# A change to a kernel

A Trainium2 kernel in raw Bass. Each change is traced through the code before it is run; then its result is given, and at the end why.

## The inputs

From the reference program:

~~~python
D_MODEL = 1024
BATCH = 1
SEQ = 256
DEPTH = 2
BRANCH_WIDTH = D_MODEL // 2
N_BRANCHES = 4
ATT_HEADS = 8
ATT_KV_HEADS = 2
ATT_HEAD_DIM = BRANCH_WIDTH // ATT_HEADS
ROT_DIM = ATT_HEAD_DIM // 4
ROPE_THETA = 500000.0
IDX_HEADS = 4
IDX_HEAD_DIM = 64
INDEX_TOPK = 256
Q_BLOCK = 128
RWKV_HEAD = 64
RWKV_HEADS = BRANCH_WIDTH // RWKV_HEAD
RWKV_DECAY_LORA = 32
RWKV_A_LORA = 32
RWKV_GATE_LORA = 96
RWKV_GN_EPS = 64e-5
POOL_WINDOWS = (2, 4, 8, 16)
POOL_GROUPS = len(POOL_WINDOWS)
POOL_GROUP_DIM = BRANCH_WIDTH // POOL_GROUPS
RET_HEADS = 8
RET_KEY_DIM = BRANCH_WIDTH // 2 // RET_HEADS
RET_VALUE_DIM = BRANCH_WIDTH // RET_HEADS
RET_CHUNK = 128
RET_THETA = 10000.0
RET_GN_EPS = 1e-6
D_FF = 4 * D_MODEL
NORM_EPS = 1e-5
A_COLS = (ATT_HEADS * ATT_HEAD_DIM, ATT_KV_HEADS * ATT_HEAD_DIM, ATT_KV_HEADS * ATT_HEAD_DIM,
          IDX_HEADS * IDX_HEAD_DIM, IDX_HEAD_DIM, IDX_HEADS)
C_COLS = (BRANCH_WIDTH,)
N_A = sum(A_COLS)
N_B = sum(B_COLS)
N_C = sum(C_COLS)
def setup_inputs(seed=0):
    out = dict(first_inputs(seed))
    for name, value in second_inputs(seed + 1).items():
        if name != "x":
            out[name + "_2"] = value
    return out
def setup_inputs(seed=0):
    import zlib
    import numpy as np
    out = dict(_drawn_inputs(seed))
    spreads = {}
    factors = {'rwkv_w2': 2.946,
     'rwkv_a0': 2.865,
     'rwkv_k_k': 2.706,
     'norm_mix_2': 6.007,
     'norm_ffn_2': 4.68,
     'gdn_a_log_2': 3.624,
     'gdn_o_norm_2': 8.0,
     'mla_q_norm_2': 8.0,
     'mla_kv_norm_2': 8.0,
     'final_norm_2': 2.958}
    for name, (base, spread) in spreads.items():
        noise = np.random.default_rng([zlib.crc32(name.encode()), seed]).standard_normal(out[name].shape)
        drawn = base * np.exp(spread * noise) if base else spread * noise
        out[name] = jnp.asarray(drawn.astype(out[name].dtype))
    for name, factor in factors.items():
        out[name] = (out[name] * factor).astype(out[name].dtype)
    return out
~~~

## The kernel

This version passes the check below. Parts that the changes do not touch are left out, as marked.

~~~python
from collections import defaultdict
from contextlib import ExitStack
from itertools import islice
import numpy as np
import concourse.bass as bass
from concourse import mybir
F32 = mybir.dt.float32
F32R = mybir.dt.float32r
U32 = mybir.dt.uint32
I32 = mybir.dt.int32
ALU = mybir.AluOpType
ACT = mybir.ActivationFunctionType
AX = mybir.AxisListType
P = 128
S = 256
TT = S // P
D = 1024
KD = D // P
DEPTH = 2
# ... lines 20 to 27 left out
NKEY = 128
PH, PK = 8, 16
EARLY, EARLY_ROUTER = 32, 24
STAGING = 4
FULL_AT = {1: 0, 2: 1, 3: 2, 5: 3, 6: 4, 7: 5}
FULL = 96
RING = 8
BANKS = 3
# ... lines 36 to 54 left out
    for base in range(0, P, period):
# ... lines 56 to 125 left out
def positive(n):
    return not isinstance(n, int) or n > 0
def two_stacks(nc, io, out):
    ctx = ExitStack()
    with ctx:
        sems = {}
        def sem(name):
            if name not in sems:
                sems[name] = ctx.enter_context(nc.semaphore(name))
            return sems[name]
# ... lines 136 to 140 left out
        def rounded(name, over, first, shape):
            t = nc.alloc_sbuf_tensor_at(name, shape, F32R, offset=address[over] + 4 * first)
            return t[(slice(None),) * len(shape)]
        arena = sb("arena", [P, 32768])
        ring = sb("ring", [P, RING, 1024])
        xT = sb("xT", [P, KD, S])
        hT = sb("hT", [P, KD, S])
# ... lines 148 to 153 left out
        mod = sb("mod", [P, DEPTH, MOD])
        cond = sb("cond", [P, 8])
        small = sb("small", [P, 128])
        early_g = vec[:, 0:2, :].rearrange("p a b -> p (a b)")
        gelu = tab[:, 0, :, :]
        w_high, w_low = rounded("w_high", "wT", 0, [P, 2, S]), rounded("w_low", "tab", 0, [P, 2, S])
# ... lines 160 to 166 stand in the diff
            return cst[:, at:at + n]
        def area(at, *dims):
            n = int(np.prod(dims))
# ... lines 170 to 181 left out
        def vcol(tile, rows, name, j=0):
            return vec[:, tile, rows[name][0] + j:rows[name][0] + j + 1]
        units = []
        tiles = {}
        stage_units = {}
        def unit_of(src, rows, k, n, dup=1):
            return [(rows, k, n * d, n, src, n * dup) for d in range(dup)]
# ... lines 189 to 193 left out
        for l in range(DEPTH):
            w = io["w_in"][l]
# ... lines 196 to 200 left out
            for name, src, r in (("w2", "rwkv_w2", 32), ("a2", "rwkv_a2", 32), ("g2", "rwkv_g2", 96)):
                for j in range(4):
                    tile((name, l, j), [unit_of(io[src][l, :, P * j:P * j + P].rearrange("(k p) n -> p k n", p=r),
# ... lines 204 to 374 left out
        RHS = uT[:, 0, 512:1024].rearrange("p (a b) -> p a b", b=P)
# ... lines 376 to 450 left out
        gates = arena[:, :].rearrange("p (t e) -> p t e", e=NKEY)
        one_d = uT[:, 0, :].rearrange("p (b t e) -> p b t e", b=2, t=4)
        one_p = uT[:, 1, :].rearrange("p (b t e) -> p b t e", b=2, t=4)
        moe_t = area(0, TT, D)
        out_t = area(0, TT, D)
# ... lines 456 to 497 left out
            out += [(qi_t[:, j, :], ("qi", l, j), "rot_att") for j in range(2)]
            return out + [(ki_t[:, 0, :], ("ki", l), "rot_att")]
        def ret_rope(l):
# ... lines 501 to 506 stand in the diff
            return ring[:, 4, (n % STAGING) * S:(n % STAGING) * S + S]
        def beside_conv():
            return [("z", j) for j in range(4)] + [(name, j) for name in ("mq", "mk", "mv") for j in range(4)]
# ... lines 510 to 514 left out
        def dsa_jobs():
            out = []
            for i in range(TT):
                for h in range(8):
                    r, g, q, ns = slice(64 * (h % 2), 64 * (h % 2) + 64), h // 4, slice(i * P, i * P + P), P * (i + 1)
                    out.append(dict(scores=[(q_t[r, h // 2, q], k_t[r, g, 0:ns])], ns=ns, scale=64 ** -0.5,
                                    bias=selbias[:, i, 0:ns], values=[v_t[:, g, t, :] for t in range(i + 1)],
                                    rows=r, dest=oA[r, h // 2, q]))
# ... lines 523 to 525 left out
        def moba_jobs():
            out = []
            for h in range(4):
                for i in range(TT):
                    q, ns = slice(i * P, i * P + P), P * (i + 1)
                    out.append(dict(scores=[(mq_t[:, h, q], mk_t[:, h, 0:ns])], ns=ns, scale=128 ** -0.5,
                                    bias=causal_bias(i), values=[mv_t[:, h, t, :] for t in range(i + 1)],
                                    rows=slice(0, P), dest=mix_t[:, 4 + h, q]))
# ... lines 534 to 543 left out
        def mla_jobs():
            out = []
            for h in range(8):
                for i in range(TT):
                    q, ns = slice(i * P, i * P + P), P * (i + 1)
                    out.append(dict(scores=[(qn_t[:, h, q], kn_t[:, h, 0:ns]), (qr_t[:, h // 2, q], kr2_t[:, h % 2, 0:ns])],
                                    ns=ns, scale=192 ** -0.5, bias=causal_bias(i),
                                    values=[lv_t[:, h, t, :] for t in range(i + 1)],
                                    rows=slice(0, P), dest=mix_t[:, h, q], projected=[("kn", h), ("lv", h)]))
            return out
        SETUP = DEPTH * (12 + len(SHIFTED) + 3) + 7
# ... lines 555 to 569 left out
        def vector_rows(eng, i, spec, name, src):
            at, n = spec[name]
            eng.dma_start(rows_in[at:at + n, i, 0:src.shape[-1]], src).then_inc(sem("setup_in"), 16)
        def matrix(src):
            return src.rearrange("(a b) -> a b", b=P)
        def layer_rows(eng, l):
# ... lines 576 to 579 left out
            for name, c0, n in SHIFTED:
                src = io["rwkv_mu"][l:l + 1, c0:c0 + n]
# ... lines 582 to 594 left out
        def _(eng):
# ... lines 596 to 602 left out
            def stream(label, moving, tokens=False, width=S):
# ... lines 604 to 608 left out
                for u in range(count):
                    m = use(label)
                    rows, k, _, _, _, w = units[m][0]
# ... lines 612 to 621 left out
                    ins.then_inc(sem("unit_done"), 1)
            def stream_split(label, high, low, ready=(None, None)):
# ... lines 624 to 627 left out
                for u in range(count):
# ... lines 629 to 633 left out
                    for part, (w, x) in enumerate(((wl, high), (wh, low), (wh, high))):
                        for i in range(k):
                            if part < 2 and ready[part]:
                                eng.wait_ge(sem(ready[part]), pe.next(ready[part]))
# ... lines 638 to 640 left out
                    ins.then_inc(sem("unit_done"), 1)
# ... lines 642 to 646 left out
                tile_ready("h_ready", KD * (norms[0] - 1) + i + 1)
# ... lines 648 to 677 left out
            def raw_tiles(labels, raw, width, square_in):
                base = KD * raws[0]
                raws[0] += 1
                for a, label in enumerate(labels):
# ... lines 682 to 693 left out
                    ins.then_inc(sem("unit_done"), 1)
            def raw_columns(labels, raw, bank):
# ... lines 696 to 704 left out
                for k in range(KD):
                    square_sum(square, k, KD, bank)
                    tile_ready("raw_ready", base + k + 1)
                    for b, wv in views:
                        ins = eng.matmul(PB[b][:, 0:S + 1], wv[:, k, :], raw[:, k, :], start=(k == 0), stop=(k == KD - 1))
                        if k == KD - 1:
                            ins.then_inc(sem("unit_done"), 1)
# ... lines 712 to 967 left out
            def experts(l):
# ... lines 969 to 971 left out
                for j in range(4):
# ... lines 973 to 976 left out
                    for a in range(4):
                        ins = eng.transpose(PB[t % BANKS][:, a * P:a * P + P], slot_view(m, P, 4, P)[:, a, :], C("ident"))
                    ins.then_inc(sem("unit_done"), 1)
# ... lines 980 to 997 left out
                for tt in range(TT):
                    for i in range(3):
                        ins = eng.transpose(PB[i][:, tt * P:tt * P + P], pick_t[:, i, tt, :], C("ident"))
                ins.then_inc(sem("pickT_mm"), 1)
# ... lines 1002 to 1019 stand in the diff
                base = 64 * l
                def group(n):
                    b = n % 2
                    eng.wait_ge(sem("one_rows"), n + (1 + base))
# ... lines 1024 to 1029 left out
                    ins.then_inc(sem("gate_mm"), 1)
                for n in range(EARLY_ROUTER, EARLY):
                    for k in range(KD):
                        group(8 * (n - EARLY_ROUTER) + k)
                        early_score(l, n, k)
                        if n + 1 < EARLY:
                            early_turn(l, n + 1, k)
# ... lines 1037 to 1051 stand in the diff
                    if positive(i * 6 + (f + fbase - 1)):
                        eng.wait_ge(sem("gelu_done"), i * 6 + (f + fbase - 1))
                    products = [(part, moving, k) for part, moving in ((1, h_high), (0, h_low), (0, h_high)) for k in range(KD)]
                    for n, (part, moving, k) in enumerate(products):
                        ins = eng.matmul(PB[6 + b][:, 0:S], u_parts[:, part, k * P:k * P + P], moving[:, k, :],
                                         start=(n == 0), stop=(n == len(products) - 1))
                    ins.then_inc(sem("exp_mm"), 1)
                def combine(i, j, first=False, last=False):
                    b = j % 2
                    eng.wait_ge(sem("wL_ready"), i * 8 + (j + 1 + base))
                    for q in range(2):
# ... lines 1063 to 1066 left out
                            ps = PB[2 * tt + q][:, :]
                            eng.matmul(ps, w_low[:, b, t], v_high[:, d], start=first, stop=False)
                            eng.matmul(ps, w_high[:, b, t], v_low[:, j % 4, d], start=False, stop=False)
                            ins = eng.matmul(ps, w_high[:, b, t], v_high[:, d], start=False, stop=last)
# ... lines 1071 to 1078 stand in the diff
                            combine(i, j - 1, first=isinstance(i, int) and i == 0 and j == 1)
                eng.wait_ge(sem("h_split"), l + 1)
                eight(0)
                with eng.Fori(1, 15) as i:
                    eight(i)
                eight(15)
                combine(15, 7, last=True)
                for k in range(KD):
                    if k % 4 == 0:
                        eng.wait_ge(sem("experts0_ev"), pe.next("experts0_ev"))
                        eng.wait_ge(sem("experts1_ev"), pe.next("experts1_ev"))
                    for tt in range(TT):
                        ins = eng.transpose(PB[4 + k // 2][:, (k % 2) * S + tt * P:(k % 2) * S + tt * P + P],
                                            moe_t[:, tt, k * P:k * P + P], C("ident"))
                    if k % 2:
                        ins.then_inc(sem("moe_mm"), 1)
            def gdn(l, fill):
# ... lines 1096 to 1111 left out
                for b in range(8):
                    ins = eng.transpose(PB[6 + b // 4][:, (b % 4) * P:(b % 4) * P + P], gcols[:, b, :], C("ident"))
# ... lines 1114 to 1116 left out
                for b in range(8):
# ... lines 1118 to 1124 left out
                    eng.transpose(ps[:, S:384], gk[:, h, q], C("ident"))
                    eng.transpose(ps[:, 384:512], gv[:, h, q], C("ident")).then_inc(sem("gdn_products"), 1)
                    if b in GDN_TOKENS:
                        projects(1)
                for b in range(8):
# ... lines 1130 to 1134 left out
                    eng.transpose(ps[:, P:S], qk_t[:, b, :], C("ident")).then_inc(sem("gdn_products"), 1)
# ... lines 1136 to 1202 left out
            def mix_ended(bank, wv):
                for i in range(4):
                    ins = eng.matmul(PB[bank][:, 0:S], wv[:, i, :], mix_t[:, i, :], start=False, stop=(i == 3))
                ins.then_inc(sem("unit_done"), 1)
# ... lines 1207 to 1301 left out
        def _(eng):
            act = Counts()
            copied = [0]
            def evac(label, dest, func=ACT.Copy, **kw):
# ... lines 1306 to 1308 left out
                eng.wait_ge(sem("unit_done"), last_unit(label))
                src = PB[t % BANKS][0:n, 0:S]
                if len(dest.shape) == 3:
                    n = dest.shape[2]
                    src = PB[t % BANKS][:, 0:S].rearrange("p (a b) -> p a b", b=P)[:, :, 0:n]
                if dest.shape[-1] == 1:
                    src = PB[t % BANKS][:, 0:1]
                if dest.shape[-1] == 512:
                    src = PB[t % BANKS][:, :]
# ... lines 1318 to 1338 left out
                    eng.activation(hT[:, k, :], hT[:, k, :], ACT.Identity, bias=mod[:, l, at:at + 1]).then_inc(sem("h_ready"), 1)
# ... lines 1340 to 1374 left out
            def attention_parts(jobs, moba=False):
# ... lines 1376 to 1380 left out
                def columns(j):
# ... lines 1382 to 1385 left out
                    eng.activation(probsT[:, j % 2, 0:job["ns"]], turn_bank(j, moba)[:, 0:job["ns"]],
                                   ACT.Copy).then_inc(sem("pT_ready"), 1)
                def outputs(j):
                    job = jobs[j]
                    eng.wait_ge(sem("pv_mm"), act.next("pv_mm"))
                    eng.activation(job["dest"], turn_bank(j, moba)[job["rows"], 256:384],
                                   ACT.Copy).then_inc(sem("pv_out"), 1)
# ... lines 1393 to 1405 left out
            def inverse(blocks, fill=iter(())):
                for n in range(5):
                    for g in range(blocks // 4):
                        eng.wait_ge(sem("sq_mm"), act.next("sq_mm"))
                        if n < 4:
                            eng.activation(MS[:, 4 * g:4 * g + 4, :].rearrange("p a b -> p (a b)"), PB[4 + 2 * g][:, :],
                                           ACT.Copy).then_inc(sem("sq_ev"), 1)
# ... lines 1413 to 1436 left out
            def retention(l, fill):
                for h in range(8):
                    r = slice(64 * (h % 2), 64 * (h % 2) + 64)
                    eng.wait_ge(sem("ret_out_mm"), act.next("ret_out_mm"))
                    eng.activation(oD[r, h // 2, :], PB[4 + h % 2][r, 0:S], ACT.Copy).then_inc(sem("ret_out_ev"), 1)
# ... lines 1442 to 1444 left out
            def rwkv(l, fill):
                for half in range(2):
                    for label in islice(fill, FILL_PLACED[half]):
                        projected(label)
                    for b in range(8):
                        eng.wait_ge(sem("block_mm"), act.next("block_mm"))
                        eng.activation(TOK[:, b, :, :].rearrange("p a b -> p (a b)"), PB[5 + 2 * (b % 2)][:, 0:384],
                                       ACT.Copy).then_inc(sem("tok_ev"), 1)
                    inverse(8, fill)
                    for c in range(2):
# ... lines 1455 to 1457 left out
                        eng.activation(US.rearrange("p a b -> p (a b)"), PB[5][:, :], ACT.Copy).then_inc(sem("u_ev"), 1)
# ... lines 1459 to 1472 left out
            def rounded_hidden(norm, high):
                for k in range(KD):
                    eng.wait_ge(sem("h_ready"), KD * norm + k + 1)
                    eng.activation(high[:, k, :], hT[:, k, :], ACT.Copy).then_inc(sem("hidden_high"), 1)
            high_made = [0]
            def weights_high(label, ahead=HIGH - 1):
                end = min(split_end(label) + ahead, split_end(last_in_parts(label)))
                for q in range(high_made[0], end):
# ... lines 1481 to 1483 left out
                    if q >= HIGH:
                        eng.wait_ge(sem("unit_done"), split_units[q - HIGH] + 1)
                    eng.activation(high_of(n)[:, 0:size], ring[:, n % RING, 0:size],
                                   ACT.Copy).then_inc(sem("weight_high"), 1)
# ... lines 1488 to 1506 left out
            def gdn(fill):
# ... lines 1508 to 1552 left out
                for b in range(8):
                    eng.wait_ge(sem("uw_mm"), act.next("uw_mm"))
                    eng.activation(uw_t[:, b, :], PB[4 + b % 4][:, 0:S], ACT.Copy).then_inc(sem("uw_ev"), 1)
                exps, columns, outputs = attention_parts(moba_jobs(), moba=True)
                for c in range(4):
# ... lines 1558 to 1563 left out
                    ins = eng.activation(mix_t[:, 0:4, CH * c:CH * c + CH],
                                         PB[5][:, 0:S].rearrange("p (a b) -> p a b", b=CH), ACT.Copy)
# ... lines 1566 to 1577 left out
            def experts(l):
# ... lines 1579 to 1586 left out
                for tt in range(TT):
                    for b in range(4):
                        eng.wait_ge(sem("key_mm"), act.next("key_mm"))
                        eng.activation(key_t[:, tt, 4 * b:4 * b + 4, :].rearrange("p a b -> p (a b)"), PB[4 + b][:, :],
                                       ACT.Copy).then_inc(sem("key_ev"), 1)
                for q in range(2):
                    early_columns(l, 0, q)
                for n in range(EARLY_ROUTER):
                    for q in range(2):
                        early_columns(l, n + 1, q)
                    early_gelu(l, n)
                    if n == EARLY_ROUTER - 4:
                        eng.wait_ge(sem("gate_logits"), act.next("gate_logits"))
                        eng.activation(cv, cv, ACT.Exp).then_inc(sem("gate_exp"), 1)
                eng.wait_ge(sem("pickT_mm"), act.next("pickT_mm"))
                for i in range(3):
# ... lines 1603 to 1609 stand in the diff
                    eng.wait_ge(sem("exp_mm"), n - 1 + NKEY * l)
                eng.activation(early_uT(n, 4 * q, 4 * q + 4), PB[4 + q][:, :], ACT.Copy).then_inc(sem("uH_ready"), 1)
            def early_gelu(l, n):
                eng.wait_ge(sem("exp_mm"), n + 1 + NKEY * l)
                if n >= STAGING:
                    eng.wait_ge(sem(f"e_stored{n % STAGING}"), 16 * (n // STAGING + EARLY // STAGING * l))
                eng.activation(staging(n), PB[6 + n % 2][:, 0:S], ACT.Gelu).then_inc(sem("gelu_done"), 1)
            def gate_matrices(l):
                base = 64 * l
                for n in range(EARLY_ROUTER, EARLY):
                    for k in range(KD):
                        g = 8 * (n - EARLY_ROUTER) + k
                        eng.wait_ge(sem("gate_mm"), g + (1 + base))
                        eng.activation(arena[:, g * 512:g * 512 + 512], PB[g % 2][:, :], ACT.Copy).then_inc(sem("gate_ev"), 1)
                        if k % 4 == 3 and n + 1 < EARLY:
                            early_columns(l, n + 1, k // 4)
                    early_gelu(l, n)
            def expert_tiles(l):
                base, fbase = NKEY * l, NKEY * l + EARLY
                def u_high(i, f):
                    if positive(i * 6 + (f + fbase)):
                        eng.wait_ge(sem("exp_mm"), i * 6 + (f + fbase))
                    for q in range(2):
                        d = slice(q * 512, q * 512 + 512)
                        eng.wait_ge(sem("u_turned"), i * 12 + (2 * f + 2 * fbase + q + 1))
                        eng.activation(u_parts[:, 0, d], PB[4 + q][:, :], ACT.Copy).then_inc(sem("uH_ready"), 1)
                def activate(i, j):
                    b = j % 2
                    if j in FULL_AT:
                        eng.wait_ge(sem("exp_mm"), i * 6 + (FULL_AT[j] + 1 + fbase))
                    if positive(i * 16 + (2 * j - 2 + 2 * base)):
                        eng.wait_ge(sem("v_free"), i * 16 + (2 * j - 2 + 2 * base))
                    if j in FULL_AT:
                        eng.activation(gelu[:, b, :], PB[6 + FULL_AT[j] % 2][:, 0:S], ACT.Gelu).then_inc(sem("gelu_done"), 1)
                    eng.wait_ge(sem("weighed"), i * 8 + (j + 1 + base))
                    eng.activation(w_high[:, b, :], gelu[:, b, :], ACT.Copy).then_inc(sem("wH_ready"), 1)
                    eng.wait_ge(sem(f"v_full{j % 4}"), i * 32 + (16 * (j // 4 + 1) + 512 * l))
                    for q in range(2):
                        d = slice(q * 512, q * 512 + 512)
                        if positive(i * 16 + (2 * j + q - 1 + 2 * base)):
                            eng.wait_ge(sem("v_free"), i * 16 + (2 * j + q - 1 + 2 * base))
                        eng.activation(v_high[:, d], ring[:, 2 + j % 4, d], ACT.Copy).then_inc(sem("vH_ready"), 1)
                def eight(i):
                    for j in range(8):
                        if j + 1 in FULL_AT:
                            u_high(i, FULL_AT[j + 1])
                        activate(i, j)
                eight(0)
                with eng.Fori(1, 15) as i:
                    eight(i)
                eight(15)
                eng.wait_ge(sem("v_free"), 2 * (base + NKEY))
                for q in range(2):
                    eng.activation(moe_t[:, 0, q * 512:q * 512 + 512], PB[q][:, :], ACT.Copy).then_inc(sem("experts0_ev"), 1)
# ... lines 1664 to 1669 left out
            eng.activation(vec[:, :, :].rearrange("p a b -> p (a b)"), PB[6][:, :], ACT.Copy).then_inc(sem("vec_ready"), 1)
            for l in range(DEPTH):
# ... lines 1672 to 1703 left out
                for j in range(DFF // P):
# ... lines 1705 to 1714 left out
                    eng.activation(up_high[:, j, :], up_t[:, j, :], ACT.Copy).then_inc(sem("up_high"), 1)
# ... lines 1716 to 1755 left out
            for q in range(2):
                eng.wait_ge(sem("out_mm"), act.next("out_mm"))
                eng.activation(out_t[:, 0, q * 512:q * 512 + 512], PB[q][:, :], ACT.Copy).then_inc(sem("out_ready"), 1)
        @block.gpsimd
        def _(eng):
# ... lines 1761 to 1777 left out
            def load_mod(l, i):
# ... lines 1779 to 1781 left out
                eng.dma_start(mod_w[0][:, i % 2, :], io["mod_w_2"][layer][P * k:P * k + P, 1024 * g:1024 * g + 1024]).then_inc(
                    sem(f"mod_in{i % 2}"), 16)
            def means(l):
                n = S + 16
                for g in range(4):
                    copied_out(("pc", l, g))
                    src = pc_t[:, g, :]
                    for k in range(g + 1):
                        dst = (pool_a, pool_b)[k % 2][:, 0, :]
                        lo, d = 2 ** (k + 1) - 1, 2 ** k
                        tt_(dst[:, lo:n], src[:, lo:n], src[:, lo - d:n - d], ALU.add).then_inc(sem("pool_step"), 1)
                        eng.wait_ge(sem("pool_step"), pool.next("pool_step"))
                        src = dst
                    x = pc_t[:, g, 16:n]
                    ts_(pooled[:, g, :], src[:, 16:n], 2.0 ** -(g + 1), None, ALU.mult).then_inc(sem("pool_step"), 1)
                    eng.wait_ge(sem("pool_step"), pool.next("pool_step"))
                    tt_(pooled[:, g, :], pooled[:, g, :], x, ALU.subtract).then_inc(sem("pool_step"), 1)
                    eng.wait_ge(sem("pool_step"), pool.next("pool_step"))
                    first = C("pool_first")[:, 16 * g:16 * g + 16]
                    tt_(pooled[:, g, 0:16], src[:, 16:32], first, ALU.mult).then_inc(sem("pool_step"), 1)
# ... lines 1802 to 1806 left out
            def gate_rows(l):
                base = 64 * l
                eng.wait_ge(sem("pickT_ev"), l + 1)
                for n in range(64):
                    b = n % 2
                    if n >= 2:
                        eng.wait_ge(sem("pool_rows"), n - 1 + base)
                        eng.wait_ge(sem("gate_mm"), n - 1 + base)
# ... lines 1815 to 1818 left out
            for l in range(DEPTH):
                eng.wait_ge(sem("h_ready"), KD * (2 * l + 1))
# ... lines 1821 to 1826 left out
                eng.dma_start(decay_t, io["decay"].rearrange("p (a b) -> p a b", b=384)).then_inc(sem("decay_in"), 16)
                for b in (2, 0, 3):
                    gated(l, b)
            eng.wait_ge(sem("h_ready"), 5 * KD)
            for i, name in enumerate(("gdn_a_log_2", "gdn_dt_bias_2")):
                eng.dma_start(ab_t[:, 0, 4 * i:4 * i + 4], io[name].to_broadcast([P, 4])).then_inc(sem("decay_in"), 16)
            for l in range(DEPTH):
                gate_rows(l)
        @block.sync
        def _(eng):
            sp = Counts()
            def table(dst, src):
                eng.dma_start(dst, src).then_inc(sem("tables_in"), 16)
            loaded = [0]
            def load_mod(l, i):
# ... lines 1842 to 1846 left out
                eng.dma_start(mod_w[1][:, i % 2, :], io["mod_w_2"][layer][P * k:P * k + P, 1024 * g:1024 * g + 1024]).then_inc(
                    sem(f"mod_full{i % 2}"), 16)
            def load_units(end):
                for n in range(loaded[0], end):
                    l, q = mlp_at.get(n, (0, 0))
# ... lines 1852 to 1856 left out
                    if n - RING + 1 > 0:
                        eng.wait_ge(sem("unit_done"), n - RING + 1)
                    for rows, k, at, width, src, total in units[n]:
                        eng.dma_start(slot_view(n, rows, k, total)[:, :, at:at + width], src).then_inc(
                            sem(f"w_full{n % RING}"), 16)
                loaded[0] = max(loaded[0], end)
            def early_loads(l):
                def store(n):
                    eng.wait_ge(sem("gelu_done"), n + 1 + NKEY * l)
# ... lines 1866 to 1871 stand in the diff
                    eng.dma_start(ring[:, n % 2, :], io["peer_u_2"][l][e * P:e * P + P, :]).then_inc(sem(f"u_full{n % 2}"), 16)
                    if n >= 4:
                        store(n - 4)
                store(EARLY - 4)
                store(EARLY - 3)
                for f in range(2):
                    eng.wait_ge(sem("u_turned"), 2 * (EARLY - 1 + f) + 2 * NKEY * l)
                    u_load(l, 0, f + 1, f)
                store(EARLY - 2)
# ... lines 1881 to 1887 stand in the diff
            def load_experts(l):
                base, fbase = NKEY * l, NKEY * l + EARLY
                def eight(i):
                    start = isinstance(i, int) and i == 0
                    for j in range(8):
                        if j in FULL_AT:
                            if not (start and j <= 2):
                                eng.wait_ge(sem("u_turned"), i * 12 + (2 * FULL_AT[j] - 2 + 2 * fbase))
                                u_load(l, i, j, FULL_AT[j])
                        else:
                            if positive(i * 8 + (j - 3 + base)):
                                eng.wait_ge(sem("weighed"), i * 8 + (j - 3 + base))
                            if start and j == 0:
                                for b in range(STAGING):
                                    eng.wait_ge(sem(f"e_stored{b}"), 16 * (EARLY // STAGING) * (l + 1))
                            eng.dma_start(early_g, early_d[rows_from(i, j // 4, 2), :]).then_inc(sem("early_full"), 16)
                        if positive(i * 16 + (2 * j - 6 + 2 * base)):
                            eng.wait_ge(sem("v_free"), i * 16 + (2 * j - 6 + 2 * base))
                        eng.dma_start(ring[:, 2 + j % 4, :], io["peer_v_2"][l][rows_from(i, j), :]).then_inc(
                            sem(f"v_full{j % 4}"), 16)
                early_loads(l)
                eng.wait_ge(sem("exp_mm"), NKEY * l + EARLY)
# ... lines 1910 to 1912 left out
                eng.wait_ge(sem("u_turned"), 2 * NKEY * (l + 1))
                eng.wait_ge(sem("v_free"), 2 * NKEY * (l + 1))
            eng.dma_start(cst[:, 0:FIRST_CONSTS], io["consts"][:, 0:FIRST_CONSTS]).then_inc(sem("x_in"), 16)
            for tt in range(TT):
                eng.dma_start(x_in[:, tt, :], io["x"][0, tt * P:tt * P + P, :]).then_inc(sem("x_in"), 16)
# ... lines 1918 to 1921 left out
            for i, name in enumerate(("positions", "positions_2")):
                table(ipos[:, i, :], io[name].to_broadcast([P, S]))
            table(cst[:, FIRST_CONSTS:], io["consts"][:, FIRST_CONSTS:])
            for l in range(DEPTH):
                load_units(stage_units[l])
                load_experts(l)
            for q in range(2):
                d = slice(q * 512, q * 512 + 512)
                eng.wait_ge(sem("out_ready"), q + 1)
                eng.wait_ge(sem("experts1_ev"), 2 * DEPTH + q + 1)
# ... lines 1932 to 1934 left out
        def _(eng):
# ... lines 1936 to 1980 left out
            def gains(l, which, raw):
                rows = VEC2[("norm_mix", "norm_ffn")[which] + str(l)][0]
                scale = mod[:, l, 24 * which + 8:24 * which + 16]
                stt_(gains_m, scale, 1.0, vec[:, 2, rows:rows + 8], ALU.add, ALU.mult).then_inc(sem("dve_step"), 1)
# ... lines 1985 to 1987 left out
            def raw_out(label, dest, relu=False):
                t = tiles[label][0]
                ps, col = PB[t % BANKS], small[:, 44:45]
                eng.wait_ge(sem("unit_done"), last_unit(label))
# ... lines 1992 to 2002 left out
            def two_norms():
                fg = VEC3["final_norm_g"][0]
                eng.wait_ge(sem("ss_ready"), dve.next("ss_ready"))
                ts_(rstd2, PB[4][:, 0:S], 1.0 / D, 1e-5, ALU.mult, ALU.add).then_inc(sem("dve_step"), 1)
                eng.wait_ge(sem("dve_step"), dve.next("dve_step"))
                stt_(rstd, rstd2, 1e-6 * D, PB[5][:, 0:S], ALU.mult, ALU.add).then_inc(sem("ss_read"), 1)
# ... lines 2009 to 2041 left out
            def indexer(l):
                copied_out(("wi", l))
                a, w = idx[:, 0, :], work[:, 0, :]
                for i in range(TT):
# ... lines 2046 to 2059 left out
                    src = a
                    for n in range(TOPK // 8):
                        eng.max(m8, src[:, 0:ns]).then_inc(sem("dve_step"), 1)
                        eng.wait_ge(sem("dve_step"), dve.next("dve_step"))
                        if n < TOPK // 8 - 1:
                            eng.match_replace(w[:, 0:ns], m8, src[:, 0:ns], TAKEN).then_inc(sem("dve_step"), 1)
                            eng.wait_ge(sem("dve_step"), dve.next("dve_step"))
                            src = w
# ... lines 2068 to 2213 left out
            def rwkv(l):
# ... lines 2215 to 2219 left out
                for half in range(2):
                    def part(x, r):
# ... lines 2222 to 2242 left out
                        tt_(INV[:, b, :], MS[:, b, :], C("ident"), ALU.add).then_inc(sem("block_ev"), 1)
# ... lines 2244 to 2271 left out
            def shift(label):
                kind, l, j = label
                t, _, _, n = tiles[label]
                to = shifted[kind[1:]][0:n, j, 1:S]
# ... lines 2276 to 2342 left out
            def gdn():
# ... lines 2344 to 2359 left out
                eng.wait_ge(sem("decay_in"), 16 * (DEPTH + 2))
# ... lines 2361 to 2392 left out
                tt_(eg_t[:, 1, :, :], gl_t[:, :, 4:8], gl_t[:, :, 0:4], ALU.subtract).then_inc(sem("gdn_scalar_in"), 1)
# ... lines 2394 to 2422 left out
                for b in range(8):
# ... lines 2424 to 2427 left out
                    tt_(INV[:, b, :], ps[:, 0:P], C("ident"), ALU.add).then_inc(sem("gdn_tr"), 1)
# ... lines 2429 to 2435 left out
                for c in range(4):
# ... lines 2437 to 2439 left out
                    tt_(vn_t[r], u, PB[4][r, :].rearrange("p (a b) -> p a b", b=P), ALU.subtract).then_inc(sem("gv_ev"), 1)
# ... lines 2441 to 2490 left out
            def logits(t):
# ... lines 2492 to 2494 left out
                tt_(cv[:, t, :, :], cv[:, t, :, :], esum[:, 0, t, :].unsqueeze(2).to_broadcast([P, 8, 16]),
                    ALU.subtract).then_inc(sem(done), 1)
# ... lines 2497 to 2547 left out
            def gate_rows(l):
                base = 64 * l
                eng.wait_ge(sem("pickT_ev"), dve.next("pickT_ev"))
                for n in range(64):
                    b, two = n % 2, slice(n * 4, n * 4 + 2)
                    if n >= 2:
                        eng.wait_ge(sem("one_rows"), n - 1 + base)
                        eng.wait_ge(sem("gate_mm"), n - 1 + base)
                    tt_(one_p[:, b, 0:2, :], C("iota").unsqueeze(1).to_broadcast([P, 2, NKEY]),
                        selT[:, 1, two].unsqueeze(2).to_broadcast([P, 2, NKEY]), ALU.is_equal)
                    for j in range(4):
                        at = slice(n * 4 + j, n * 4 + j + 1)
                        ins = ts_(one_d[:, b, j, :], C("iota"), selT[:, 0, at], selT[:, 2, at], ALU.is_equal, ALU.mult)
# ... lines 2561 to 2566 stand in the diff
                        eng.wait_ge(sem("uH_ready"), i * 12 + (2 * f + 2 * fbase + q + 1))
                        tt_(u_parts[:, 1, d], PB[4 + q][:, :], u_parts[:, 0, d].bitcast(F32), ALU.subtract).then_inc(sem("uL_ready"), 1)
                def weigh(i, j):
                    b = j % 2
                    e = i * 8 + j
                    col = slice(e, e + 1) if isinstance(e, int) else bass.ds(e, 1)
                    w = gelu[:, b, :]
                    if j in FULL_AT:
                        eng.wait_ge(sem("gelu_done"), i * 6 + (FULL_AT[j] + 1 + fbase))
                        active = w
                    else:
                        eng.wait_ge(sem("early_full"), i * 32 + (16 * (j // 4 + 1) + 512 * l))
                        if positive(i * 16 + (2 * j - 2 + 2 * base)):
# ... lines 2580 to 2583 left out
                    tt_(w_low[:, b, :], w, w_high[:, b, :].bitcast(F32), ALU.subtract).then_inc(sem("wL_ready"), 1)
                    for q in range(2):
                        d = slice(q * 512, q * 512 + 512)
                        eng.wait_ge(sem("vH_ready"), i * 16 + (2 * j + q + 1 + 2 * base))
# ... lines 2588 to 2599 stand in the diff
                    eight(i)
                eight(15)
                eng.wait_ge(sem("v_free"), 2 * (base + NKEY))
                for q in range(2):
# ... lines 2604 to 2619 left out
            for l in range(DEPTH):
                inv_norm(D, 1e-5)
# ... lines 2622 to 2626 left out
                scaled(hT, vec[:, l, 0:8], "h_ready")
# ... lines 2628 to 2660 left out
                for j in range(DFF // P):
# ... lines 2662 to 2669 left out
                    tt_(up_low[:, j, :], up_t[:, j, :], up_high[:, j, :].bitcast(F32), ALU.subtract).then_inc(sem("up_split"), 1)
# ... lines 2671 to 2719 left out
def kernel(**inputs):
# ... lines 2721 to 2725 left out
    arrays, io = {}, {}
# ... lines 2727 to 2729 left out
    for name, a in laid_out.items():
        arrays[f"in_{name}"] = a
        io[name] = nc.dram_tensor(f"in_{name}", a.shape, _mybir.dt.from_np(a.dtype), kind="ExternalInput").ap()
# ... lines 2733 to 2735 left out
~~~

## The check

Each version is built for the chip and then run in the instruction-level simulator with its race detector on. The run must end, and the outputs must be finite and agree with the reference within bounds. A version can fail by a data race, a semaphore race, a deadlock, NaN or inf, wrong values, a read of memory that it has not written, or a refusal by the build. The simulator fills memory that was never written with NaN and refuses most reads of bytes that still belong to an earlier tile.

## Change 1, to the kernel above

~~~diff
--- before.py
+++ after.py
@@ -160,7 +160,8 @@
         u_parts = rounded("u_parts", "uT", 0, [P, 2, 1024])
         v_high = rounded("v_high", "selT", 0, [P, 1024])
         v_low = rounded("v_low", "ring", 2 * 1024, [P, 4, 1024])
-        h_high, h_low = rounded("h_high", "ring", 6 * 1024, [P, KD, S]), rounded("h_low", "hT", 0, [P, KD, S])
+        h_turned = ring[:, 6:8, :].rearrange("p b (k s) -> p (b k) s", s=S)
+        h_high, h_low = rounded("h_high", "hT", 0, [P, KD, S]), rounded("h_low", "ring", 6 * 1024, [P, KD, S])
         PB = [ctx.enter_context(nc.psum_tensor(f"bank{i}", [P, 512], F32)) for i in range(8)]
         def C(name):
             at, n = CONST_AT[name]
@@ -501,6 +502,13 @@
             return ([(rq_t[:, j, :], ("rq", l, j), "rot_ret") for j in range(2)]
                     + [(rk_t[:, j, :], ("rk", l, j), "rot_ret") for j in range(2)])
         early_d = nc.dram_tensor("early_scores", (EARLY * P, S), F32).ap()
+        QUADS, RUN = 4, D // 4
+        FULL_LOAD = 16 * QUADS
+        U_SLOT = 16 * (EARLY // 2) + FULL_LOAD * (FULL // 2)
+        def turned_columns(n, k):
+            return ring[:, n % 2, :].rearrange("p (a k j) -> p k a j", a=QUADS, j=32)[:, k]
+        def blocks_of(f, q):
+            return ring[:, f % 2, :].rearrange("p (e k j) -> p k e j", e=QUADS, j=32)[:, 4 * q:4 * q + 4]
         def early_uT(n, first, end):
             return ring[:, 2 + n % 2, first * P:end * P]
         def staging(n):
@@ -1002,18 +1010,20 @@
                 eng.wait_ge(sem("pickT_ev"), pe.next("pickT_ev"))
             def early_turn(l, n, k):
                 if k == 0:
-                    eng.wait_ge(sem(f"u_full{n % 2}"), 16 * (n // 2 + 1) + 1024 * l)
+                    eng.wait_ge(sem(f"u_full{n % 2}"), 16 * (n // 2 + 1) + U_SLOT * l)
                 if k % 4 == 0 and positive(2 * n - 1 + k // 4 + 2 * NKEY * l):
                     eng.wait_ge(sem("uH_ready"), 2 * n - 1 + k // 4 + 2 * NKEY * l)
-                ins = eng.transpose(PB[4 + k // 4][:, (k % 4) * P:(k % 4) * P + P], ring[:, n % 2, k * P:k * P + P], C("ident"))
+                ins = eng.transpose(PB[4 + k // 4][:, (k % 4) * P:(k % 4) * P + P], turned_columns(n, k), C("ident"))
                 if k % 4 == 3:
                     ins.then_inc(sem("u_turned"), 1)
             def early_score(l, n, k):
                 if k == 0:
+                    if n == 0:
+                        eng.wait_ge(sem("h_turned"), 256 * (l + 1))
                     eng.wait_ge(sem("uH_ready"), 2 * n + 2 + 2 * NKEY * l)
                     if positive(n - 1 + NKEY * l):
                         eng.wait_ge(sem("gelu_done"), n - 1 + NKEY * l)
-                ins = eng.matmul(PB[6 + n % 2][:, 0:S], early_uT(n, k, k + 1), hT[:, k, :], start=(k == 0), stop=(k == KD - 1))
+                ins = eng.matmul(PB[6 + n % 2][:, 0:S], early_uT(n, k, k + 1), h_turned[:, k, :], start=(k == 0), stop=(k == KD - 1))
                 if k == KD - 1:
                     ins.then_inc(sem("exp_mm"), 1)
             def gate_matrices(l):
@@ -1037,15 +1047,6 @@
                 eng.wait_ge(sem("gate_ev"), base + 64)
             def expert_tiles(l):
                 base, fbase, lbase = NKEY * l, NKEY * l + EARLY, FULL * l
-                def turn(i, f):
-                    eng.wait_ge(sem(f"u_full{f % 2}"), i * 48 + (16 * (f // 2 + 1 + EARLY // 2) + 1024 * l))
-                    for q in range(2):
-                        if positive(i * 12 + (2 * f + 2 * lbase + q - 1)):
-                            eng.wait_ge(sem("uL_ready"), i * 12 + (2 * f + 2 * lbase + q - 1))
-                        for k in range(4):
-                            ins = eng.transpose(PB[4 + q][:, k * P:k * P + P],
-                                                ring[:, f % 2, (4 * q + k) * P:(4 * q + k) * P + P], C("ident"))
-                        ins.then_inc(sem("u_turned"), 1)
                 def score(i, f):
                     b = f % 2
                     eng.wait_ge(sem("uL_ready"), i * 12 + (2 * f + 2 + 2 * lbase))
@@ -1071,8 +1072,6 @@
                         ins.then_inc(sem("v_free"), 1)
                 def eight(i):
                     for j in range(8):
-                        if j + 1 in FULL_AT:
-                            turn(i, FULL_AT[j + 1])
                         if j in FULL_AT:
                             score(i, FULL_AT[j])
                         if j or not isinstance(i, int) or i:
@@ -1603,7 +1602,8 @@
                     ins = eng.activation(selT[:, i, :], PB[i][:, 0:S], ACT.Copy)
                 ins.then_inc(sem("pickT_ev"), 1)
                 eng.wait_ge(sem("unit_done"), stage_units[l])
-                eng.activation(h_high, hT, ACT.Copy).then_inc(sem("hH_ready"), 1)
+                eng.wait_ge(sem("h_turned"), 256 * (l + 1))
+                eng.activation(h_high, h_turned, ACT.Copy).then_inc(sem("hH_ready"), 1)
             def early_columns(l, n, q):
                 eng.wait_ge(sem("u_turned"), 2 * n + q + 1 + 2 * NKEY * l)
                 if n >= 2:
@@ -1866,6 +1866,12 @@
                     eng.dma_start(early_d[n * P:n * P + P, :], staging(n)).then_inc(sem(f"e_stored{n % STAGING}"), 16)
                 eng.wait_ge(sem("unit_done"), loaded[0])
                 for n in range(EARLY):
+                    if n == 2:
+                        eng.wait_ge(sem("h_ready"), KD * (2 * DEPTH + 2 * l + 2))
+                        for a in range(QUADS):
+                            for m in range(4):
+                                eng.dma_start(h_turned[32 * a:32 * a + 32, m:KD:4, :],
+                                              hT[32 * m:32 * m + 32, 2 * a:2 * a + 2, :]).then_inc(sem("h_turned"), 16)
                     if n >= 2:
                         eng.wait_ge(sem("u_turned"), 2 * n - 2 + 2 * NKEY * l)
                     e = 4 * n
@@ -1881,7 +1887,10 @@
                 store(EARLY - 1)
             def u_load(l, i, j, f):
                 rows = slice(j * P, j * P + P) if isinstance(i, int) and i == 0 else rows_from(i, j)
-                eng.dma_start(ring[:, f % 2, :], io["peer_u_2"][l][rows, :]).then_inc(sem(f"u_full{f % 2}"), 16)
+                for a in range(QUADS):
+                    to = ring[32 * a:32 * a + 32, f % 2, :].rearrange("p (e c) -> p e c", c=RUN)
+                    src = io["peer_u_2"][l][rows, RUN * a:RUN * a + RUN].rearrange("(e i) c -> i e c", e=QUADS)
+                    eng.dma_start(to, src).then_inc(sem(f"u_full{f % 2}"), 16)
             def rows_from(i, j, count=8):
                 first = i * (count * P) + j * P
                 return slice(first, first + P) if isinstance(first, int) else bass.ds(first, P)
@@ -2561,6 +2570,11 @@
                     ins.then_inc(sem("one_rows"), 1)
             def expert_tiles(l):
                 base, fbase = NKEY * l, NKEY * l + EARLY
+                def turn(i, f):
+                    eng.wait_ge(sem(f"u_full{f % 2}"), i * (3 * FULL_LOAD) + (FULL_LOAD * (f // 2 + 1) + 16 * (EARLY // 2) + U_SLOT * l))
+                    for q in range(2):
+                        eng.transpose(PB[4 + q][:, :].rearrange("p (k e j) -> p k e j", e=QUADS, j=32),
+                                      blocks_of(f, q)).then_inc(sem("u_turned"), 1)
                 def u_low(i, f):
                     for q in range(2):
                         d = slice(q * 512, q * 512 + 512)
@@ -2588,12 +2602,17 @@
                         tt_(v_low[:, j % 4, d], ring[:, 2 + j % 4, d], v_high[:, d].bitcast(F32), ALU.subtract).then_inc(sem("vL_ready"), 1)
                 def eight(i):
                     for j in range(8):
-                        if j + 1 in FULL_AT:
-                            u_low(i, FULL_AT[j + 1])
+                        f = FULL_AT.get(j + 1)
+                        if f is not None:
+                            u_low(i, f)
                         weigh(i, j)
+                        if f is not None and not (isinstance(i, int) and i == 15 and f == 5):
+                            turn(i, f + 1)
+                eng.wait_ge(sem("uH_ready"), 2 * (base + EARLY))
+                turn(0, 0)
                 eng.wait_ge(sem("hH_ready"), l + 1)
                 eng.wait_ge(sem("exp_mm"), NKEY * l + EARLY)
-                tt_(h_low, hT, h_high.bitcast(F32), ALU.subtract).then_inc(sem("h_split"), 1)
+                tt_(h_low, h_turned, h_high.bitcast(F32), ALU.subtract).then_inc(sem("h_split"), 1)
                 eng.wait_ge(sem("gate_ev"), 64 * (l + 1))
                 eight(0)
                 with eng.Fori(1, 15) as i:
~~~

### Trace

1. The hunks, in order.
- Names: `h_turned` is a view of ring slots 6 and 7. `h_high` moves over `hT` and `h_low` over ring 6 and 7.
- Constants and views: `QUADS`=4, `RUN`=256, `FULL_LOAD`=64, `U_SLOT`=16·16+64·48=3328; `turned_columns`, `blocks_of`.
- PE early: the `u_full` base changes, the transpose input is strided, and the score reads `h_turned` after semaphore `h_turned`.
- PE experts: `turn` and its calls are removed (banks 4, 5; `u_full`, `uL_ready`, `u_turned`).
- ACT: `h_high` is copied from `h_turned`, with an added wait.
- SP: 16 DMAs from `hT` to `h_turned` before n=2. `u_load` becomes four DMAs.
- DVE: `turn` does 32x32 transposes into banks 4 and 5, with a primer `turn(0, 0)` and calls after `weigh`. `h_low` now comes from `h_turned`.

2. Does the permutation agree on both operands? `turned_columns` takes column d=256a+32k+j to partition 32a+j. In `hT`, d lies in block 2a+k//4 at partition 32(k%4)+j. The DMA for (a,m) writes `h_turned[32a.., m:KD:4]`, k=m and m+4, from `hT[32m.., 2a:2a+2]`. So k=m gets block 2a and k=m+4 gets block 2a+1. Sample a=3, k=6, j=1: d=961, block 7, partition 65. The DMA m=2 gives partition 64+1 and block 7. They agree.

3. Full tiles: `u_load` places u[32e+i, 256a+c] at partition 32a+i, free 256e+c. `blocks_of` orders blocks (k,e) of 32 columns. A DVE transpose works within 32x32 blocks, as the Trainium skill's Vector engine page says, so out[32a+j, k·128+32e+i] = u[32e+i, 256a+32k+j]. Bank 4+q holds k=4q..4q+3, 4·128=512 fp32, one bank. The score pairs `k * P` with `moving[:, k, :]`: the same d and the same expert order.

4. Is the transpose legal? Input is SBUF fp32 and output PSUM fp32, a 4-byte write that VectorE may make. The input has three free dims with steps 32, 256, 1, and a 32-wide innermost run. The PE early input [P,4,32] flattens to 128 columns against a 2-D output. The Trainium skill does not say whether a builder shape check objects to either; no printed line refuses them, and this stays a residual risk.

5. `h_turned` counts: 16 DMAs × 16 = 256 per layer. Waits are 256 and 512, always the total, so no partial sum can meet them. The PE waits at n=0, later n follow in order. ACT waits too, and DVE is behind `hH_ready`. Could SP block? The copies stand before the n=2 `u_turned` wait and need only `h_ready` and `unit_done`; tiles 0 and 1 are already loaded. No cycle.

6. Is `h_ready` ≥ KD·(2·DEPTH+2l+2) reachable, being 48 for l=0 and 64 for l=1? GpSimd uses `KD * (2 * l + 1)` in the first stack and `5 * KD` for the second stack's first norm. Two norms per layer put the ffn norm at 6·KD and 8·KD. The lines that would show whether the last mix norm also increments it are left out. The count fits everything printed.

7. Overwrites. `h_high` now lands on `hT`. The copy waits for the projections (`unit_done` at `stage_units[l]`) and the 16 DMAs (`h_turned` wait). Early scores no longer read `hT`. `h_low` overwrites `h_turned` in place elementwise, after `exp_mm` ≥ NKEY·l+32 and `hH_ready`, so the PE early reads and the ACT copy are over. Slots 6 and 7 are not touched by staging (4), early uT (2, 3) or v loads (2 to 5).

8. `u_full` values. Slot 0, layer 0: early ends at 256. `turn(0,0)` waits 64+256=320. f=2 waits 384. `turn(0,6)` waits 0+64·4+256=512, the same as i=1, f=0: 192+64+256. A middle trip i=7, f=1, slot 1: 1344+64+256=1664; 21 earlier full loads plus this one give 22·64+256=1664. The end is 256+48·64=3328=`U_SLOT`. Could two loads of a slot overlap? `u_load` for f waits `2 * FULL_AT[j] - 2 + 2 * fbase`, i.e. tile f-2 transposed, which itself waited for its load. Only one group is in flight.

9. Turn coverage: primer tile 0; each trip turns f+1 for f=0..5, the last being the next trip's tile 0. i=15, f=5 is skipped. 96 tiles × 2 = 192, plus 64 early = 256 = 2·NKEY, which SP's final wait asks.

10. The removed PE wait on `uL_ready` protected banks 4 and 5. Now `turn(i,f+1)` follows `u_low(i,f)` on DVE, and `u_low` waited `uH_ready`, so ACT's read is over. DVE's own reads are over before the write: `weigh`, in between, waits `wH_ready`, which ACT gives only after waiting `weighed`. The read-after-write case, which needs its own order, is met too: ACT waits `u_turned`, then `u_low` waits `uH_ready`, which follows it. The primer waits `uH_ready` ≥ 2·(base+32), so the last early PE write and ACT read are behind it; increments of `u_turned` by PE and DVE are ordered by the same chain.

11. The removed turn also kept `u_high` off `uT` until the PE left the gate matrices. Is `one_d` overwritten early now? ACT's own `gate_matrices` waits `gate_mm` for all 64 groups before `expert_tiles`, so PE reads of `one_d` and `one_p` are finished.

12. Deadlock in the DVE order? Worst case is j=6: `turn(i,6)` needs SP at (i+1,1). SP first passes (i,7) needing tile 3 turned, then (i+1,0) needing `weighed` 8i+5 and `v_free` 16i+10, combines 0..4. Combine 4 needs `score(i,3)`, whose `u_low` ran at j=4, and `weigh` 4. Then `u_turned` through tile 4, turned at j=4. All precede. j=2 needs tile 3 at SP j=5: `v_free` 16i+2 at j=4, 16i+4 only after that load, and tile 1 turned. Also satisfied. PE and ACT in trips i ≥ 1 need tile 0, turned after `weigh(i-1,6)`, and ACT has by then done activate 6; in trip 0 tile 0 is the primer's.

13. Layer end: PE moe transposes write banks 4 to 7 after all `uL_ready`, and no surplus turn is pending. Next unit loads into slots 6 and 7 wait all `v_free`, behind every PE read of `h_low`.

14. Weighing: no fault was found. The riskiest new access is DVE's transpose into banks 4 and 5, closed by `u_low`'s `eng.wait_ge(sem("uH_ready"), ...)` in front of it. What remains uncertain is builder acceptance of the multi-dim transposes and the unseen `h_ready` increments. The forecast is a pass.

Verdict before the run: it passes the check (chance of passing: 77 in 100).

### Result

The version was refused by the build.

~~~text
AssertionError: matmul: the stationary operand (lhsT) lowers to [[8192, 128], [256, 4], [1, 32]], which must be a [K, M] pattern with exactly one free dimension (got 3 dims including the partition dim); slice or rearrange lhsT so its free dims merge (the compiler back end: "RHS AP can only have one free dimension")
  line 602, in two_stacks: @block.tensor
  line 1289, in _: experts(l)
  line 999, in experts: early_turn(l, 0, k)
  line 1016, in early_turn: ins = eng.transpose(PB[4 + k // 4][:, (k % 4) * P:(k % 4) * P + P], turned_columns(n, k), C("ident"))
~~~

## Trying a fix

The build refuses `early_turn`: `turned_columns(n, k)` is the stationary operand, and its pattern is 128 partitions, then [256, 4] and [1, 32]. The quad step of 256 does not continue the 32-column run, so two free dimensions remain where one is allowed. Step 4 flattened them without that merge. The new `turned_columns` set this off; the vector engine's `turn` is not a matmul. This repair gives each early transpose 128 adjacent columns, and the score then pairs them with plain `hT`. But `h_high` now overlies `hT`, and its copy precedes `gate_matrices`, where early scores 24 to 31 still read `hT`. The copy must therefore follow the last early score. Permuting the loads instead would need finer DMA patterns, perhaps new counts.

~~~diff
--- before.py
+++ after.py
@@ -506,6 +506,4 @@
         FULL_LOAD = 16 * QUADS
         U_SLOT = 16 * (EARLY // 2) + FULL_LOAD * (FULL // 2)
-        def turned_columns(n, k):
-            return ring[:, n % 2, :].rearrange("p (a k j) -> p k a j", a=QUADS, j=32)[:, k]
         def blocks_of(f, q):
             return ring[:, f % 2, :].rearrange("p (e k j) -> p k e j", e=QUADS, j=32)[:, 4 * q:4 * q + 4]
@@ -1014,15 +1012,13 @@
                 if k % 4 == 0 and positive(2 * n - 1 + k // 4 + 2 * NKEY * l):
                     eng.wait_ge(sem("uH_ready"), 2 * n - 1 + k // 4 + 2 * NKEY * l)
-                ins = eng.transpose(PB[4 + k // 4][:, (k % 4) * P:(k % 4) * P + P], turned_columns(n, k), C("ident"))
+                ins = eng.transpose(PB[4 + k // 4][:, (k % 4) * P:(k % 4) * P + P], ring[:, n % 2, k * P:k * P + P], C("ident"))
                 if k % 4 == 3:
                     ins.then_inc(sem("u_turned"), 1)
             def early_score(l, n, k):
                 if k == 0:
-                    if n == 0:
-                        eng.wait_ge(sem("h_turned"), 256 * (l + 1))
                     eng.wait_ge(sem("uH_ready"), 2 * n + 2 + 2 * NKEY * l)
                     if positive(n - 1 + NKEY * l):
                         eng.wait_ge(sem("gelu_done"), n - 1 + NKEY * l)
-                ins = eng.matmul(PB[6 + n % 2][:, 0:S], early_uT(n, k, k + 1), h_turned[:, k, :], start=(k == 0), stop=(k == KD - 1))
+                ins = eng.matmul(PB[6 + n % 2][:, 0:S], early_uT(n, k, k + 1), hT[:, k, :], start=(k == 0), stop=(k == KD - 1))
                 if k == KD - 1:
                     ins.then_inc(sem("exp_mm"), 1)
@@ -1602,7 +1598,4 @@
                     ins = eng.activation(selT[:, i, :], PB[i][:, 0:S], ACT.Copy)
                 ins.then_inc(sem("pickT_ev"), 1)
-                eng.wait_ge(sem("unit_done"), stage_units[l])
-                eng.wait_ge(sem("h_turned"), 256 * (l + 1))
-                eng.activation(h_high, h_turned, ACT.Copy).then_inc(sem("hH_ready"), 1)
             def early_columns(l, n, q):
                 eng.wait_ge(sem("u_turned"), 2 * n + q + 1 + 2 * NKEY * l)
@@ -1625,4 +1618,7 @@
                             early_columns(l, n + 1, k // 4)
                     early_gelu(l, n)
+                eng.wait_ge(sem("unit_done"), stage_units[l])
+                eng.wait_ge(sem("h_turned"), 256 * (l + 1))
+                eng.activation(h_high, h_turned, ACT.Copy).then_inc(sem("hH_ready"), 1)
             def expert_tiles(l):
                 base, fbase = NKEY * l, NKEY * l + EARLY
~~~

Early operands are again adjacent columns against plain `hT`. The last `early_gelu` waits `exp_mm` at NKEY·l + 32, so the moved copy overwrites `hT` only after every early score. Full tiles keep the permuted order. The vector engine waits `hH_ready` after its gate rows and primer, neither of which needs that copy, so no cycle arises. Risks remain in the builder's view of the vector transposes and in the unseen `h_ready` counts. Chance of passing: 73 in 100.

The patched version failed with a data race.

~~~text
RaceCondition: Single-core race (core 0)
WRITE(h_low_55) without proper synchronization with prior op READ(weight_low_57) which is PE instruction #1786, but this WRITE is only synchronized with PE instructions through #1777.
Prior Instruction I-2418 :  PE Matmult wait:S[hidden_high]>=9 out=[dt.float32@bank2_set:[[512, 128], [1, 256]]] in=[dt.float32r@hidden_high_58_set:[[2048, 128], [1, 256]], dt.float32r@weight_low_57_set+6144:[[8192, 128], [1, 128]]] start_tensor_calc=True stop_tensor_calc=False tile_size=(128, 128) tile_position=(0, 0) 
Current Instruction I-23311 : DVE TensorTensor wait:S[hidden_high]>=9 out=[dt.float32r@h_low_55_set:[[2048, 128], [1, 256]]] in=[dt.float32@hT_set:[[2048, 128], [1, 256]], dt.float32@hidden_high_58_set:[[2048, 128], [1, 256]]] op=AluOpType.subtract  update:S[hidden_split]++1
~~~

### A second try, on top of the first

The build now accepts the early transposes, so the first fault is gone and one it hid shows. The current instruction is a vector subtract of `hidden_high` from `hT` into `h_low`, signalling `hidden_split`. No printed line issues it, so a left-out hidden split likely uses the name `h_low`. Before the change that name lay on `hT` and the subtract was in place. Change 1 moved it to `"ring", 6 * 1024`. The prior read, by the tensor engine, is of `weight_low` plus 6144, which is 6 times 1024, so ring slot 6 of weights; the write is ordered only through instruction 1777, not 1786. A wait would still destroy weights. The name must return to `hT`, and the experts' low part needs its own name over slots 6 and 7, in `products` and the final subtract.

~~~diff
--- before.py
+++ after.py
@@ -162,5 +162,6 @@
         v_low = rounded("v_low", "ring", 2 * 1024, [P, 4, 1024])
         h_turned = ring[:, 6:8, :].rearrange("p b (k s) -> p (b k) s", s=S)
-        h_high, h_low = rounded("h_high", "hT", 0, [P, KD, S]), rounded("h_low", "ring", 6 * 1024, [P, KD, S])
+        h_high, h_low = rounded("h_high", "hT", 0, [P, KD, S]), rounded("h_low", "hT", 0, [P, KD, S])
+        turned_low = rounded("turned_low", "ring", 6 * 1024, [P, KD, S])
         PB = [ctx.enter_context(nc.psum_tensor(f"bank{i}", [P, 512], F32)) for i in range(8)]
         def C(name):
@@ -1049,5 +1050,5 @@
                     if positive(i * 6 + (f + fbase - 1)):
                         eng.wait_ge(sem("gelu_done"), i * 6 + (f + fbase - 1))
-                    products = [(part, moving, k) for part, moving in ((1, h_high), (0, h_low), (0, h_high)) for k in range(KD)]
+                    products = [(part, moving, k) for part, moving in ((1, h_high), (0, turned_low), (0, h_high)) for k in range(KD)]
                     for n, (part, moving, k) in enumerate(products):
                         ins = eng.matmul(PB[6 + b][:, 0:S], u_parts[:, part, k * P:k * P + P], moving[:, k, :],
@@ -2609,5 +2610,5 @@
                 eng.wait_ge(sem("hH_ready"), l + 1)
                 eng.wait_ge(sem("exp_mm"), NKEY * l + EARLY)
-                tt_(h_low, h_turned, h_high.bitcast(F32), ALU.subtract).then_inc(sem("h_split"), 1)
+                tt_(turned_low, h_turned, h_high.bitcast(F32), ALU.subtract).then_inc(sem("h_split"), 1)
                 eng.wait_ge(sem("gate_ev"), 64 * (l + 1))
                 eight(0)
~~~

The left-out split writes `hT` in place again, as in the passing version, and no longer touches weight slots. `turned_low` is an alias and takes no new space; it is written only after `hH_ready` and the last early score. The main risk is that the failure came before the expert stage, so the permuted loads, the vector transposes and the `u_full` totals are still unproved. A left-out use of `h_high` would also matter. Chance of passing: 74 in 100.

The patched version passed the check.

The pass bears out the adjacent columns, the moved copy and the separate `turned_low` together; none was tested alone. It was not run on a chip. The patch cures both faults and keeps the permuted full tiles and vector transposes. It gives up the permuted order for the early tiles, and it puts the `h_high` copy after the gate copies in the scalar engine's `gate_matrices` instead of before them. The lines of the hidden split and of `weight_low` are left out. The race report itself names `h_low_55` as the output of the subtract. That `weight_low` begins with the ring is inferred from its row of 8192 elements, which is 8·1024, and from its clash with `h_low`. "A wait would still destroy weights" remains a guess: no run tried one.

## Why change 1 failed

The rule comes from the refusal: outside DoubleRow, a TensorE stationary operand, as lowered, may have only one free dimension. Two free dims merge when the outer step equals the inner step times the inner count, here 1·32, and the quad step is not that. The replaced slice of adjacent columns met the rule.

The second run adds a rule about aliases. An alias placed by offset carries its address with its name, so moving a name moves the writes of every user of it. Before the change `h_low` lay on `hT`, and a split that subtracts from `hT` into `h_low` ran in place. Over ring slots 6 and 7 the same write falls on weights that the matmuls read, with no semaphore for it. With the name back on `hT`, and the experts' part under a name of its own over those slots, the check passes.

On a chip. The build refuses this version, so no program exists and nothing reaches a chip.

The trace in hindsight. Step 4 reached the right operand and then closed it wrongly: "The PE early input [P,4,32] flattens to 128 columns against a 2-D output". Counting 4·32 = 128 elements shows only that the sizes match. The step kept a "residual risk", which the last step outweighed.

The shape was computable from the printed rearrange, and the replaced slice had one free dimension, as does `slot_view(m, P, 4, P)[:, a, :]` in another PE transpose. Step 4 also treated the PE and VectorE transposes as one question, although only the PE input becomes a stationary matmul operand. VectorE's `turn` stayed as it was and passed.

Step 7 asked what else uses slots 6 and 7 during the expert stage. It did not ask who else writes through the name `h_low` in other stages, when those slots hold streamed weights. Many lines are left out, so such a user could not be excluded, and the trace did not name it as a risk.

Step 2 proved the permutation consistent, which says nothing of whether TensorE can be given it. The recounts in step 8 hold: 512 for `turn(0,6)`, 1664 for i=7, f=1, and 3328 at the end. The patched version keeps those counts and passed.

To carry over. When a change gives a TensorE transpose or matmul a rearranged stationary operand, write out its [step, count] list and check that the free dims merge into one, the outer step equal to inner step times inner count; a matching element count is not enough. When a change moves an existing alias to other bytes, look for all users of the name, in the other stages too, or give the new place a new name.
